# A change to a kernel

A Trainium2 kernel in raw Bass. Each change is traced through the code before it is run; then its result is given, and at the end why.

## The inputs

From the reference program:

~~~python
D_MODEL = 1024
BATCH = 1
SEQ = 256
DEPTH = 1
SB_HEADS = 8
SB_HEAD_DIM = 64
MLA_HEADS = 8
QK_NOPE_DIM = 64
QK_ROPE_DIM = 32
V_HEAD_DIM = 64
Q_LORA_RANK = 256
KV_LORA_RANK = 128
SB_WIDTH = SB_HEADS * SB_HEAD_DIM
MLA_WIDTH = MLA_HEADS * V_HEAD_DIM
D_MIX = SB_WIDTH + MLA_WIDTH
IN_COLS = 3 * SB_WIDTH + Q_LORA_RANK + KV_LORA_RANK + QK_ROPE_DIM
D_FF = 2816
CONV_WIDTH = 3
PLE_DIM = 256
Q_BLOCK = 128
ROPE_THETA = 10000.0
NORM_EPS = 1e-6
MAX_POS_OFFSET = 4096
CHUNK = 64
D_MIX_2 = D_MODEL
C_CONV = D_MIX_2 // 4
CONV_WIDTH_2 = 31
N_HEADS = 8
HEAD_DIM = 64
D_ATT = N_HEADS * HEAD_DIM
D_Q_LAT = 256
D_KV_LAT = 128
IDX_HEADS = 8
IDX_DIM = 64
TOPK_MAX = 256
C_POOL = D_MIX_2 // 4
POOL_WINDOWS = (2, 4, 8, 16)
POOL_GROUP = C_POOL // 4
N_GROUPS = 4
EXPERTS_PER_GROUP = 8
N_EXPERTS = N_GROUPS * EXPERTS_PER_GROUP
D_EXPERT = 512
MOE_BLOCK = 128
EPS = 1e-6
IN_SPLITS = (C_CONV, C_CONV, D_Q_LAT, D_KV_LAT, IDX_HEADS * IDX_DIM, IDX_DIM, IDX_HEADS, C_POOL)
def setup_inputs(seed=0):
    out = dict(first_inputs(seed))
    for name, value in second_inputs(seed + 1).items():
        if name != "x":
            out[name + "_2"] = value
    return out
def setup_inputs(seed=0):
    import zlib
    import numpy as np
    out = dict(_drawn_inputs(seed))
    spreads = {}
    factors = {'conv_b': 6.183,
     'g_ple_gate': 5.526,
     'b_ple_gate': 8.0,
     'norm1_g_2': 8.0,
     'conv_b_2': 52.749,
     'conv_ln_g_2': 8.0,
     'conv_ln_b_2': 50.986,
     'q_norm_g_2': 8.0,
     'kv_norm_g_2': 8.0,
     'w_uq_2': 3.159,
     'w_uk_2': 3.061,
     'pool_scale_2': 5.623,
     'norm2_g_2': 5.33,
     'router_g_b_2': 8.0,
     'router_e_b_2': 8.0}
    for name, (base, spread) in spreads.items():
        noise = np.random.default_rng([zlib.crc32(name.encode()), seed]).standard_normal(out[name].shape)
        drawn = base * np.exp(spread * noise) if base else spread * noise
        out[name] = __import__('jax').numpy.asarray(drawn.astype(out[name].dtype))
    for name, factor in factors.items():
        out[name] = (out[name] * factor).astype(out[name].dtype)
    return out
~~~

## The kernel

This version passes the check below. Parts that the changes do not touch are left out, as marked.

~~~python
import math
import itertools
import concourse.bass as bass
from concourse import mybir
from contextlib import ExitStack
import numpy as np
F32 = mybir.dt.float32
F32R = mybir.dt.float32r
I32 = mybir.dt.int32
ALU = mybir.AluOpType
ACT = mybir.ActivationFunctionType
AX = mybir.AxisListType
S = 256
NE = 32
GROUPS = NE // 4
RING = 7
# ... lines 17 to 25 left out
COLS = [
    ("g_q_lat", 2), ("g_kv_lat", 1), ("g_grp", 8), ("g_post_mix", 8), ("g_pre_ffn", 8),
    ("conv_w", 132), ("conv_b", 44), ("g_post_ffn", 8), ("g_ple_gate", 8), ("b_ple_gate", 8), ("g_post_ple", 8),
    ("c", 8), ("mod_b", 48), ("norm1_g", 8), ("conv_k2", 62), ("conv_b2", 2), ("ln_g", 2), ("ln_b", 2),
# ... lines 30 to 32 left out
NCOLS = 0
for _n, _c in COLS:
    COL[_n] = (NCOLS, _c)
    NCOLS += _c
CONSTS = [("ident", 128), ("ntri", 128), ("ones", 128), ("freq", 1), ("sign", 1), ("rev", 16), ("iota", 32), ("rcount", 512)]
CON = {}
NCON = 0
# ... lines 40 to 58 stand in the diff
        self.sem, self.step, self.value, self.final, self.at = sem, step, 0, 0, {}
    def __getitem__(self, key):
        return (self.sem, self.at[key]) if key in self.at or Program.counted else None
class Issue:
    def __init__(self, ins):
        self.ins = ins
    def then_inc(self, signal, *key):
        signal.value += signal.step
        signal.at[key[0] if len(key) == 1 else key] = signal.value
        if self.ins is not None:
            self.ins.then_inc(signal.sem, signal.step)
        return (signal.sem, signal.value)
class Program:
# ... lines 72 to 74 left out
    def wait_ge(self, *marks):
        for mark in marks:
            if mark is None:
                continue
            sem, value = mark
            if value > self.passed.get(id(sem), 0):
                self.passed[id(sem)] = value
                if self.e is not None:
                    self.e.wait_ge(sem, value)
# ... lines 84 to 87 left out
    def activation(self, o, i, f, **kw):
        return Issue(self.e and self.e.activation(o, i, f, **kw))
    def copy(self, o, i, scale=1.0):
        return Issue(self.e and self.e.activation(o, i, ACT.Copy, scale=scale))
# ... lines 92 to 95 left out
    def tensor_tensor(self, o, a, b, op):
        return Issue(self.e and self.e.tensor_tensor(o, a, b, op))
# ... lines 98 to 116 left out
    def products_sum(self, o, a, b, total):
        return Issue(self.e and self.e.tensor_tensor_reduce(out=o, in0=a, in1=b, scale=1.0, scalar=0.0, op0=ALU.mult, op1=ALU.add,
                                                            accum_out=total))
    def dma_start(self, o, i):
        return Issue(self.e and self.e.dma_start(o, i))
def build(nc, A, out):
    with ExitStack() as ctx:
# ... lines 124 to 135 left out
        hT = sb("hT", [128, 2048])
        sq = sb("sq", [128, 2048])
        yT = sb("yT", [128, 2048])
        with nc.sbuf_tensor("fr", [128, 17408], F32R) as fr:
            pass
        ar = sb("ar", [128, 17408])
        cols = sb("cols", [128, NCOLS])
        con = sb("con", [128, NCON])
# ... lines 144 to 146 left out
        misc = sb("misc", [128, 304])
# ... lines 148 to 152 left out
        pe_in, act_in, dve_in, pool_in = signals("in")
        pe_stick, act_stick, dve_stick, pool_stick = signals("stick")
        pe_lat, act_lat, dve_lat, pool_lat = signals("lat")
        pe_mod, act_mod, dve_mod, pool_mod = signals("mod")
        pe_soft, act_soft, dve_soft, pool_soft = signals("soft")
        pe_wo, act_wo, dve_wo, pool_wo = signals("wo")
        pe_joint, act_joint, dve_joint, pool_joint = signals("joint")
        pe_up, act_up, dve_up, pool_up = signals("up")
# ... lines 161 to 163 left out
        pe_conv, act_conv, dve_conv, pool_conv = signals("conv")
        pe_out2, act_out2, dve_out2, pool_out2 = signals("out2")
        pe_route, act_route, dve_route, pool_route = signals("route")
        pe_exp, act_exp, dve_exp, pool_exp = signals("exp")
# ... lines 168 to 174 stand in the diff
        over_in = [Signal(sem(f"over_ring{i}"), 16) for i in range(RING)]
        over_stored = Signal(sem("over_stored"), 16)
        def slot(name, j):
            i = PLACE[name, j]
            return ring[:, i * SLOT:(i + 1) * SLOT]
        def loaded(name, j, half=0):
            j = RUN_OF[j] if name == "exps" else j
            return ring_in[PLACE[name, j]][name, j, half]
        def expert_rows(j):
            n = RUNS.get(RUN_OF[j], 1)
            o = (j - RUN_OF[j]) * SLOT
            if n == 1:
                return A["exps"][[i for i in range(3 * NE) if RUN_OF[i] not in RUNS].index(j)]
            return A[f"exps{n}"][[i for i in RUNS if RUNS[i] == n].index(RUN_OF[j])][:, o:o + SLOT]
        def expert_run(j):
            n = RUNS[j]
            return A[f"exps{n}"][[i for i in RUNS if RUNS[i] == n].index(j)]
        def col(name, k=0, n=1):
            o = COL[name][0] + k
            return cols[:, o:o + n]
        def cn(name):
            o, n = CON[name]
            return con[:, o:o + n]
        def tile(buf, k, o=0):
            return buf[:, o + k * S:o + (k + 1) * S]
        def bank(b, lo=0, hi=512):
# ... lines 201 to 214 left out
        eps, nones = misc[:, 0:1], misc[:, 128:256]
# ... lines 216 to 221 left out
        oT, lat = hT, yT
        pos_i = ar[:, 15360:15360 + S].bitcast(I32)
        rx0 = ar[:, rxo:rxo + S]
        x_hi, x_lo = fr[:, qm:qm + 2048], fr_r[:, 0:2048]
        cm = yT[:, 1536:1920]
        cmv = by(cm, 128)[:, 0:3:2, :]
        rcol, silu_c, mod, small = misc[:, 4:6], misc[:, 8:16], misc[:, 256:304], misc[:, 16:48]
# ... lines 229 to 237 left out
        def part(name, k):
            j, step, n = part_src[name]
            buf = part_place[part_at[name, k]]
            return slot("win", j)[:, step * k:step * k + n], buf[:, 0:n], buf[:, 512:512 + n]
        OX, OW = (0, 2048), [4096, 5120] + [7680 + 1024 * k for k in range(6)]
        WO_ORDER = [(0, 0), (0, 1), (0, 2), (0, 3), (1, 0), (1, 1), (1, 2), (1, 3)] + [(n, k) for n in range(2) for k in range(4, 8)]
        def wo_part(n, k):
# ... lines 245 to 251 stand in the diff
        def weight_place(n):
            buf, o = (fr, WP + 1024 * (n % 4)) if n % 4 < 2 else (fr_h, 1024 * (n % 4 - 2))
            return buf[:, o:o + 512], buf[:, o + 512:o + 1024]
        def conv_place(j, part_):
# ... lines 256 to 262 left out
        pT, eT, brow, pH = 0, 512, 2560, 3584
        GX, GW = (4096, 6144), [8192 + 1024 * k for k in range(6)] + [WP, WP + 1024]
        ZB = {(0, 0): 0, (1, 0): 7, (0, 1): 6, (1, 1): 1}
        def ple_parts(q):
            s, r = slot("wple", 0), fr_slots[PLACE["wple", 0]]
# ... lines 268 to 278 left out
        ut = misc[:, 128:256]
# ... lines 280 to 282 left out
        ki, wit, wi = ar[:, kiT:kiT + S], ar[64:72, wiT:wiT + S], misc[:, 80:96]
# ... lines 284 to 298 left out
        sums = ar[:, 768:1024]
# ... lines 300 to 392 left out
        def tensor(pe):
            def column_sums(b, squares):
                n = len(squares)
                for k, (x, ready) in enumerate(squares):
                    q = 32 * (k % 4)
                    pe.wait_ge(ready)
                    t = pe.matmul(ps[q:q + 32, b, 0:S], ones[:, 0:32], x, k < 4, k >= n - 4)
                return t
# ... lines 401 to 445 left out
            column_sums(0, [(tile(sq, k), act_in["sq", k // 4]) for k in range(8)]).then_inc(pe_in, "sums")
# ... lines 447 to 593 left out
            def values(kind, i, pbuf, v, *ready):
# ... lines 595 to 620 left out
            def out_products(js, n, ks):
                for k, j in itertools.product(ks, js):
# ... lines 623 to 627 left out
                    pe.wait_ge(dve_wo["x_lo", k])
# ... lines 629 to 633 left out
            pe.wait_ge(dve_mod["mod", 0])
            column_sums(5, [(tile(sq, k), act_wo["osq", k // 2]) for k in range(4)]).then_inc(pe_wo, "sums", 1)
            mod_total(1)
            out_products(range(2), 1, range(1))
            pe.wait_ge(act_wo["sums", 1])
# ... lines 639 to 643 left out
            def to_features(name, TB, tokens=(0, 1), apart=False):
                for j in tokens:
                    pe.wait_ge(dve_joint[name, "dg", j], dve_joint[name, "mt", j, 1])
                    for k in range(8):
# ... lines 648 to 650 left out
                        if k % 2:
                            t.then_inc(pe_joint, name, "turn", j, k // 2)
            def token_sums(name, b, *free):
                pe.wait_ge(*free)
                column_sums(b, [(tile(sq, k), act_joint[name, "xsq", k // 2]) for k in range(8)]).then_inc(pe_joint, name, "sums")
            def token_columns(name, b):
                pe.wait_ge(act_joint[name, "sums"])
                for j in range(2):
                    t = pe.matmul(ps[:, b, S + j:S + j + 1], sd[:, 0, 128 * j:128 * j + 128], ones[:, 0:1], True, True)
                t.then_inc(pe_joint, name, "cols")
            pe.wait_ge(act_wo["o", 1])
            to_features("mix", (6, 7, 0, 1))
            for j in range(11):
                for k in range(8):
                    wh, wl = weight_place(8 * j + k)
                    pe.wait_ge((pool_up if ("lo", j, k) in POOL_UP else dve_up)["lo", j, k])
                    xh, xl = tile(fr, k, XH), tile(fr, k, XL)
                    if j == 0:
                        pe.wait_ge(act_up["x_hi", k])
                    for m in range(4):
                        if k == 0 and m % 2 == 0:
                            pe.wait_ge(*((dve_up["conv", j - 2, m // 2],) if j > 1 else
                                         (dve_joint["mix", "x", 7],) if j else (dve_mod["mod", 1], act_wo["root", 1])))
# ... lines 674 to 678 left out
                    if j == 0:
                        pe.wait_ge(dve_up["x_lo", k])
                        for m in range(4):
                            o, c = half(up_bank(j, m // 2), m % 2), slice(128 * m, 128 * m + 128)
# ... lines 683 to 689 stand in the diff
                        pe.wait_ge(dve_joint["mix", "rrecip"])
                        turned_over(3, misc[:, 118:120]).then_inc(pe_joint, "mix", "over")
            def down(f, j, n):
                wh, wl = weight_place(DOWN_ORDER.index((f, n)))
                fh, fl = (fr[:, o + S * f + 128 * j:o + S * f + 128 * j + 128] for o in (FH, FL))
                o = bank(DB[j, n])
                pe.wait_ge(dve_down["lo", f, n], pool_up["f_lo", f // 2])
                if f == 0:
                    pe.wait_ge(act_joint["mix", "rroot"], dve_joint["mix", "row"])
# ... lines 699 to 720 left out
            def gate(j, n, k):
# ... lines 722 to 724 left out
                pe.wait_ge((pool_gate if ("lo", n, k) in POOL_GATE else dve_gate)["lo", n, k], dve_gate["x_lo", k])
# ... lines 726 to 936 left out
            square_columns(tile(sq, 3), False).then_inc(pe_route, "cols")
# ... lines 938 to 979 left out
            for g in range(GROUPS):
                x0 = 1024 * (g % 2)
# ... lines 982 to 1066 left out
        def scalar(act):
# ... lines 1068 to 1085 left out
            act.wait_ge(pe_in["sums"])
            act.copy(sd[:, 0, :], half(0, 0)).then_inc(act_in, "sums")
            act.wait_ge(pe_in["total"], dve_in["eps"])
            row_root(sd[:, 0, :], half(0, 1), 32 * 1024).then_inc(act_in, "root")
            for i, dst in enumerate((sinT, cosT)):
                act.wait_ge(dve_in["angle", i])
# ... lines 1092 to 1099 left out
            def stick_logs(i):
                a, l = pair(sA, i), pair(sB, i)
                act.wait_ge(pe_stick["z", i], pe_stick["sums", i - 2] if i > 1 else None)
# ... lines 1103 to 1107 left out
            def stick_exp(i):
                act.wait_ge(pe_stick["sums", i], pe_stick["values", i - 2] if i > 1 else None)
                act.activation(as2(pair(wT, i)), two(2 * (i % 2)), ACT.Exp).then_inc(act_stick, "w", i)
            def stick_out(p):
                act.wait_ge(pe_stick["values", 2 * p + 1])
# ... lines 1113 to 1115 left out
            act.wait_ge(landed["con"]["all"], dve_stick["nones"])
# ... lines 1117 to 1137 left out
            stick_exp(1)
            for k in range(5, 8):
                act.wait_ge(pe_lat["v", k - 5])
                rounded("v", k, act_lat)
# ... lines 1142 to 1147 stand in the diff
            act.tables("natural_log_exp_and_others")
            stick_logs(2)
            stick_logs(3)
            def query_top(i):
# ... lines 1152 to 1174 left out
            def turned(kind, i, p):
                act.wait_ge(pe_soft[kind, "turn", i], pe_soft[kind, "values", i - 2] if i > 1 else None)
                act.copy(as2(p), two(2 * (i % 2))).then_inc(act_soft, kind, "turned", i)
            def out_rounded(n, k):
                src, hi, _ = wo_part(n, k)
                act.wait_ge(loaded("wo", n), pe_soft["mla", "scores", 3])
# ... lines 1181 to 1184 left out
            def out_input(k):
                act.wait_ge(dve_wo["norm", k])
                act.copy(tile(fr, k, OX[0]), tile(hT, k)).then_inc(act_wo, "x_hi", k)
            def mla_out(p):
                o = oT[:, 1024 + 512 * p:1536 + 512 * p]
                act.wait_ge(pe_soft["mla", "values", 2 * p + 1])
# ... lines 1191 to 1193 left out
            def group_sums(g):
                act.wait_ge(pe_wo["sums", g])
                act.copy(sd[:, g, :], half(5 if g else 7, 0)).then_inc(act_wo, "sums", g)
# ... lines 1197 to 1233 left out
            def up_rounded(j, k):
                act.wait_ge(loaded("wup", j), pe_up[(8 * j + k - 4) // 8, (k - 4) % 8] if 8 * j + k > 3 else None)
                weight_rounded(8 * j + k, slot("wup", j)[:, 512 * k:512 * k + 512], act_up, "hi", j, k)
            def token_square(name, j, n, src):
                i = 2 * j + n
                act.activation(sq[:, 512 * i:512 * i + 512], src, ACT.Square, accum_out=partial[:, i:i + 1]).then_inc(act_joint, name, "sq", j, n)
            def token_root(name, j):
                act.wait_ge(dve_joint[name, "total", j])
                row_root(fac[:, 2 + j:3 + j], fac[:, j:j + 1], 1024).then_inc(act_joint, name, "root", j)
            def x_squares(name):
                for i in range(4):
                    act.wait_ge(dve_joint[name, "x", 2 * i + 1])
                    act.activation(sq[:, i * 512:(i + 1) * 512], xT[:, i * 512:(i + 1) * 512], ACT.Square).then_inc(act_joint, name, "xsq", i)
            def joint_row(name, b, c):
                act.wait_ge(pe_joint[name, "sums"])
                act.copy(sd[:, 0, :], half(b, 0)).then_inc(act_joint, name, "sums")
                act.wait_ge(pe_joint[name, "cols"])
                row_root(misc[:, c:c + 2], ps[:, b, S:S + 2], 32 * 1024).then_inc(act_joint, name, "rroot")
            up_rounded(0, 0)
            up_rounded(0, 1)
            for n in range(2):
                for j in range(2):
                    act.wait_ge(pe_wo[j, n, 7])
                    token_square("mix", j, n, bank(2 * j + n))
                    if n:
                        token_root("mix", j)
            up_rounded(0, 2)
            up_rounded(0, 3)
            def up_input(k):
                act.wait_ge(dve_joint["mix", "x", k])
                act.copy(tile(fr, k, XH), tile(xT, k), col("g_pre_ffn", k)).then_inc(act_up, "x_hi", k)
            for i in range(4):
                up_input(2 * i)
                if i == 3:
                    up_rounded(0, 6)
                up_input(2 * i + 1)
                if i == 3:
                    up_rounded(0, 7)
                act.activation(sq[:, i * 512:(i + 1) * 512], xT[:, i * 512:(i + 1) * 512], ACT.Square).then_inc(act_joint, "mix", "xsq", i)
                if i in (1, 2):
# ... lines 1274 to 1284 stand in the diff
                for i in range(2):
                    f = 2 * j + i + 22 * p
                    act.activation(conv_place(j, p)[:, S * i:S * i + S], half(up_bank(j, p), i), ACT.Identity, scale=col("conv_w", 88 + f),
                                   bias=col("conv_b", f)).then_inc(act_up, "base", j, p, i)
            def conv_step(j, step):
                if step == 3:
                    conv_base(j, 0)
                elif step == 4:
                    conv_base(j, 1)
                elif step == 5:
                    act.wait_ge(dve_up["conv", j, 0])
                    act.activation(conv_place(j, 0), conv_place(j, 0), ACT.Gelu_apprx_tanh).then_inc(act_up, "gelu", j)
                elif step == 9:
# ... lines 1298 to 1316 stand in the diff
                if i == 1:
# ... lines 1318 to 1323 stand in the diff
                    w, hi, _ = ple_parts((i - 30) // 3)
                    act.wait_ge(loaded("wple", 0))
                    act.copy(hi, w).then_inc(act_gate, "ple", (i - 30) // 3)
                if i == 27:
                    p, hi, _ = p_parts()
                    act.wait_ge(landed["p"]["all"])
# ... lines 1330 to 1340 left out
            def gate_rounded(n, k):
                src, hi, _ = gate_part(n, k)
                act.wait_ge(loaded("wgate", n), pe_gate[1, 0, k] if n else pe_down[21, 1, 1])
                act.copy(hi, src).then_inc(act_gate, "hi", n, k)
            def gate_input(k):
                act.wait_ge(dve_joint["ffn", "x", k])
                act.copy(tile(fr, k, GX[0]), tile(xT, k), col("g_ple_gate", k)).then_inc(act_gate, "x_hi", k)
# ... lines 1348 to 1367 left out
            for n in range(2):
                for j in range(2):
# ... lines 1370 to 1373 left out
                    if n and j:
                        act.activation(misc[:, 2:3], eps, ACT.Sqrt).then_inc(act_gate, "tables")
# ... lines 1376 to 1472 left out
                act.activation(tile(sq, k % 4) if k else sums, tile(xT, k), ACT.Square).then_inc(act_out2, "xsq", k)
# ... lines 1474 to 1522 left out
        def vector(dve):
# ... lines 1524 to 1526 left out
                dve.tensor_tensor(lo, src, hi.bitcast(F32), ALU.subtract).then_inc(signal, "lo", name, k)
            dve.memset(misc[:, 0:1], EPS).then_inc(dve_in, "eps")
            dve.memset(yT[:, 0:256], 0.0).then_inc(dve_in, "zeros")
            for i in range(2):
                for k in range(4 * i, 4 * i + 4):
                    dve.wait_ge(landed[("x0", "x0", "x2", "x2", "x4", "x4", "x4", "x4")[k]]["all"])
                    dve.tensor_scalar(tile(hT, k), tile(xT, k), g_pre_mix[:, k:k + 1], None, ALU.mult).then_inc(dve_in, "h", k)
                for k in range(4 * i, 4 * i + 4):
                    dve.wait_ge(act_in["x_hi", k])
                    dve.tensor_tensor(tile(x_lo, k), tile(hT, k), tile(x_hi, k).bitcast(F32), ALU.subtract).then_inc(dve_in, "x_lo", k)
            pf, kk = ar[R2, rt:rt + S], ar[R2, rt + S:rt + 2 * S]
            dve.wait_ge(landed["pos"]["all"])
            t = dve.tensor_copy(pf, pos_i[R2, :]).then_inc(dve_in, "pos")
            dve.wait_ge(t, landed["con"]["all"])
            t = dve.tensor_scalar(pf, pf, con[R2, CON["freq"][0]:CON["freq"][0] + 1], None, ALU.mult).then_inc(dve_in, "freq")
            for i, (add, dst) in enumerate(((0.0, sinT), (0.25, cosT))):
                o = ar[R2, dst:dst + S]
                dve.wait_ge(t)
                t = dve.tensor_scalar(kk, pf, 1.0 / (2 * math.pi), add, ALU.mult, ALU.add).then_inc(dve_in, "turns", i)
                dve.wait_ge(t)
                t = dve.tensor_scalar(kk, kk, MAGIC, MAGIC, ALU.add, ALU.subtract).then_inc(dve_in, "whole", i)
                dve.wait_ge(t)
                t = dve.scalar_tensor_tensor(o, kk, -C1, pf, ALU.mult, ALU.add).then_inc(dve_in, "less1", i)
                dve.wait_ge(t)
                t = dve.scalar_tensor_tensor(o, kk, -C2, o, ALU.mult, ALU.add).then_inc(dve_in, "less2", i)
                dve.wait_ge(t)
                t = dve.scalar_tensor_tensor(o, kk, -C3, o, ALU.mult, ALU.add).then_inc(dve_in, "less3", i)
                dve.wait_ge(t)
                t = dve.tensor_scalar(o, o, add * 2 * math.pi, 3.1415925, ALU.add, ALU.min).then_inc(dve_in, "below", i)
                dve.wait_ge(t)
                t = dve.tensor_scalar(o, o, -3.1415925, None, ALU.max).then_inc(dve_in, "angle", i)
            for k in range(6):
                rest(dve_in, "k", k, act_in["hi", "k", k])
            dve.wait_ge(act_in["root"])
            dve.reciprocal(rx0, sd[:, 0, :]).then_inc(dve_in, "rx")
            dve.wait_ge(pe_in["q", 7], dve_in["rx"])
            for j in range(2):
                o = ar[:, qT + 512 * j:qT + 512 * j + 512]
                dve.scalar_tensor_tensor(by(o, S), by(bank(4 + j), S), 0.125, wide(rx0, 2), ALU.mult, ALU.mult).then_inc(dve_in, "q", j)
            o = ar[R2, sinT:sinT + S]
            dve.wait_ge(act_in["table", 0])
            dve.tensor_scalar(o, o, con[R2, CON["sign"][0]:CON["sign"][0] + 1], None, ALU.mult).then_inc(dve_in, "sin")
            for k in range(6, 8):
                rest(dve_in, "k", k, act_in["hi", "k", k])
# ... lines 1571 to 1573 left out
            dve.tensor_scalar(rcol, ps[:, 1, 0:2], 1.0 / 128, None, ALU.mult).then_inc(dve_in, "rcol")
            for k in range(3, 5):
                rest(dve_lat, "lat", k, act_lat["hi", "lat", k])
            for j in range(2):
                o = ar[:, kT + 512 * j:kT + 512 * (j + 1)]
                dve.wait_ge(pe_in["k", 7, 2 * j])
# ... lines 1580 to 1585 stand in the diff
                dve.scalar_tensor_tensor(l, two(2 * (i % 2)), 0.0, l, ALU.max, ALU.add).then_inc(dve_stick, "soft", i)
            stick_soft(0)
            stick_soft(1)
# ... lines 1589 to 1601 left out
            dve.wait_ge(pe_lat["lat", 7], act_in["table", 1], dve_in["sin"])
# ... lines 1603 to 1611 left out
                dve.wait_ge(act_lat["root", i])
                dve.reciprocal(rb[:, i, :], sd[:, i, :]).then_inc(dve_lat, "r", i)
            dve.wait_ge(dve_lat["r", 0], landed["cols"]["all"])
            for k in range(2):
# ... lines 1616 to 1621 stand in the diff
            x2 = by(ar[R, o:o + 512], S)
            cb = ar[R, cosT:cosT + S].rearrange("p (o t) -> p o t", o=1).broadcast_to([32, 2, S])
            sb_ = ar[RS, sinT:sinT + S].rearrange("p (o t) -> p o t", o=1).broadcast_to([32, 2, S])
            for i in range(4):
# ... lines 1626 to 1630 left out
                t = dve.tensor_tensor(x2, by(ps[RS, b, :], S), sb_, ALU.mult).then_inc(dve_lat, "q_sin", i)
                dve.wait_ge(t)
                dve.tensor_tensor(x1, x1, x2, ALU.add).then_inc(dve_lat, "qm", i)
# ... lines 1634 to 1654 left out
            def mod_sum(s):
                j = (6, 8, 10)[s]
                dve.wait_ge(pe_mod["slot", j], pe_mod["slot", j + 1], pe_mod["total", s - 1] if s else None)
                dve.tensor_copy(ar[:, modp:modp + 512], bank(4 if s else 5)).then_inc(dve_mod, "sum", s)
            def mod_total(s):
# ... lines 1660 to 1662 left out
                dve.wait_ge(pe_mod["total", s], dve_mod["mod", 1] if s == 2 else None)
                dve.tensor_tensor(o, turned, mb, ALU.add).then_inc(dve_mod, "mod", s)
# ... lines 1665 to 1667 left out
                dve.tensor_tensor(lo, src, hi.bitcast(F32), ALU.subtract).then_inc(dve_wo, "lo", n, k)
            def out_input(k):
                hi, lo = (tile(fr, k, o) for o in OX)
                dve.wait_ge(act_wo["x_hi", k])
                dve.tensor_tensor(lo, tile(hT, k), hi.bitcast(F32), ALU.subtract).then_inc(dve_wo, "x_lo", k)
# ... lines 1673 to 1719 left out
            def token_copy(name, j, n, src, *free):
                i = 2 * j + n
                dve.wait_ge(act_joint[name, "sq", j, n], *free)
                dve.tensor_copy(mt[:, 512 * i:512 * i + 512], src).then_inc(dve_joint, name, "mt", j, n)
            def token_total(name, j):
                dve.wait_ge(act_joint[name, "sq", j, 1])
                dve.tensor_tensor(fac[:, j:j + 1], partial[:, 2 * j:2 * j + 1], partial[:, 2 * j + 1:2 * j + 2], ALU.add).then_inc(
                    dve_joint, name, "total", j)
            def token_diagonal(name, j):
                dve.wait_ge(act_joint[name, "root", j])
# ... lines 1730 to 1739 left out
            def add_turned(name, k, b, gain):
                x = tile(xT, k)
                dve.wait_ge(pe_joint[name, "turn", 0, k // 2], pe_joint[name, "turn", 1, k // 2])
                dve.scalar_tensor_tensor(x, half(b, k % 2), gain, x, ALU.mult, ALU.add).then_inc(dve_joint, name, "x", k)
            def joint_row(name, c):
                dve.wait_ge(act_joint[name, "rroot"])
                dve.reciprocal(misc[:, c + 2:c + 4], misc[:, c:c + 2]).then_inc(dve_joint, name, "rrecip")
            tokens_leave("mix", {(j, n): 2 * j + n for j in range(2) for n in range(2)})
            def input_rest(k):
                dve.wait_ge(act_up["x_hi", k])
                dve.scalar_tensor_tensor(tile(fr, k, XL), tile(xT, k), col("g_pre_ffn", k), tile(fr, k, XH).bitcast(F32),
                                         ALU.mult, ALU.subtract).then_inc(dve_up, "x_lo", k)
            def normed(j, p):
                u = by(bank(up_bank(j, p)), S)
                dve.wait_ge(pe_up[j, 7], dve_joint["mix", "row"])
                dve.tensor_tensor(u, u, wide(rb[:, 1, :], 2), ALU.mult).then_inc(dve_up, "normed", j, p)
            def up_rest(j, k):
                if ("lo", j, k) not in POOL_UP:
                    hi, lo = weight_place(8 * j + k)
                    dve.wait_ge(act_up["hi", j, k])
                    dve.tensor_tensor(lo, slot("wup", j)[:, 512 * k:512 * k + 512], hi.bitcast(F32), ALU.subtract).then_inc(dve_up, "lo", j, k)
            for k in range(9):
                if k < 8:
# ... lines 1763 to 1780 stand in the diff
                    y, u = conv_place(j, p)[:, S * i:S * i + S], half(up_bank(j, p), i)
                    dve.wait_ge(*((act_up["base", j, p, 1], dve_up["normed", j, p]) if d == 1 else (dve_up["tap", j, p, i],)))
# ... lines 1783 to 1812 stand in the diff
                dve.tensor_tensor(lo, down_src(f, n), hi.bitcast(F32), ALU.subtract).then_inc(dve_down, "lo", f, n)
                if i in DOWN_COLUMNS:
                    mod_column(4 + DOWN_COLUMNS.index(i))
# ... lines 1816 to 1818 left out
                if i > 5 and i % 2 == 0:
                    conv_step(10, i // 2 - 1)
            tokens_leave("ffn", DB, pool_up["f_lo", 10])
            def gate_input(k):
                hi, lo = (tile(fr, k, o) for o in GX)
                dve.wait_ge(act_gate["x_hi", k])
                dve.scalar_tensor_tensor(lo, tile(xT, k), col("g_ple_gate", k), hi.bitcast(F32), ALU.mult, ALU.subtract).then_inc(dve_gate, "x_lo", k)
            for k in range(8):
                add_turned("ffn", k, k // 2, col("g_post_ffn", k))
# ... lines 1828 to 1835 left out
                dve.tensor_tensor(lo, src, hi.bitcast(F32), ALU.subtract).then_inc(dve_gate, "lo", 1, k)
            def add_turned_tokens(j, k):
                x = tile(xT, k)[:, 128 * j:128 * j + 128]
                b, o = ((6, 7, 0, 1)[k // 2], 128 * (k % 2)) if j else ((2, 3)[k // 4], 128 * (k % 4))
                dve.wait_ge(pe_joint["ple", "turn", j, k // 2 if j else k // 2 | 1])
                dve.scalar_tensor_tensor(x, bank(b, o, o + 128), col("g_post_ple", k), x, ALU.mult, ALU.add).then_inc(
                    dve_joint, "ple", *(("x", k) if j else ("first", k)))
            for n in range(2):
                for j in range(2):
                    i = 2 * j + n
                    y, g = mt[:, 512 * i:512 * i + 512], ar[:, eT + 512 * i:eT + 512 * i + 512]
                    dve.wait_ge(pe_gate[j, n, 7], dve_joint["ffn", "rrecip"], landed["brow"]["all"], pe_joint["ffn", "turn", 1, 3])
# ... lines 1848 to 1864 left out
                dve.tensor_tensor(lo, src, hi.bitcast(F32), ALU.subtract).then_inc(dve_in2, "lo", j, k)
# ... lines 1866 to 1889 left out
                    dve.tensor_tensor(lo, src, hi.bitcast(F32), ALU.subtract).then_inc(dve_in2, "lo", 2)
# ... lines 1891 to 2076 left out
        def gpsimd(pool):
# ... lines 2078 to 2080 left out
            def spread_cond(i, t, *free):
# ... lines 2082 to 2084 left out
                pool.wait_ge(t, act_mod["silu"])
# ... lines 2086 to 2109 left out
            def conv_step(j, step, t):
                g, v = conv_place(j, 0), conv_place(j, 1)
                if step == 8:
                    pool.wait_ge(t, act_up["gelu", j], dve_up["conv", j, 1])
                    t = pool.tensor_tensor(g, g, v, ALU.mult).then_inc(pool_up, "f", j)
                elif step == 9:
# ... lines 2116 to 2127 stand in the diff
                        t = rest(pool_up, ("lo", j, k), slot("wup", j)[:, 512 * k:512 * k + 512], *weight_place(8 * j + k), t,
                                 act_up["hi", j, k])
                    if j > 1 and k == 0:
                        t = conv_step(j - 2, 9, t)
                t = conv_step(j - 1, 8, t)
            t = conv_step(9, 9, t)
            for step in (8, 9):
                t = conv_step(10, step, t)
# ... lines 2136 to 2149 left out
            pool.wait_ge(t, loaded("wsm2", 0))
# ... lines 2151 to 2153 left out
            pool.wait_ge(t, dve_mod["mod", 2])
# ... lines 2155 to 2168 left out
            for lo, src, c in ((0, p2, 0), (64, p4, 0), (0, p8, 1), (64, p16, 1)):
                o = CON["rcount"][0] + S * c
                pool.wait_ge(t, landed["rcount"]["all"])
                t = pool.tensor_tensor(ar[lo:lo + 64, pmx + S * c:pmx + S * c + S], ar[lo:lo + 64, src + 16:src + 272],
                                       con[lo:lo + 64, o:o + S], ALU.mult).then_inc(pool_conv, "mean", c)
# ... lines 2174 to 2179 left out
            for k in range(1, 7):
                pool.wait_ge(t, act_out2["xsq", k], act_out2["xsq", 0])
                t = pool.tensor_tensor(sums, sums, tile(sq, k % 4), ALU.add).then_inc(pool_out2, "squares", k)
# ... lines 2183 to 2187 left out
        def used(name, j, half=1):
# ... lines 2189 to 2196 left out
            return {
                ("win", 1): (pe_in["k", 7, 2],), ("win", 3): (pe_lat["lat", 7],), ("win", 2): (pe_lat["v7", 1],), ("wqkv", 0): (pe_lat["vm", 1],),
                ("wo", 0): (dve_wo["lo", 0, 7], pool_wo["lo", 0, 5]), ("wo", 1): (dve_wo["lo", 1, 6], pool_wo["lo", 1, 7]),
# ... lines 2200 to 2203 left out
        def sync(sp):
            for n, o, i in (("x0", xg[:, 0:520], A["xg"][:, 0:520]),
                            ("w0", ring[:, 0:512], A["win"][0][:, 0:512]), ("w1", ring[:, 512:1024], A["win"][0][:, 512:1024]),
                            ("x2", xg[:, 520:1032], A["xg"][:, 520:1032]), ("w2", ring[:, 1024:2048], A["win"][0][:, 1024:2048]),
                            ("x4", xg[:, 1032:2056], A["xg"][:, 1032:2056]), ("w4", ring[:, 2048:3072], A["win"][0][:, 2048:3072]),
                            ("w6", ring[:, 3072:4096], A["win"][0][:, 3072:4096]), ("cols", cols[:, :], A["cols"]),
                            ("con", con[:, 0:rco], A["con"][:, 0:rco]), ("pos", pos_i, A["pos"])):
                sp.dma_start(o, i).then_inc(landed[n], "all")
            def ring_load(name, j):
                n = {("win", 3): 3584, ("wqkv", 0): 3072, ("wdown", 5): 2048, ("wple", 0): 2048, ("win2", 3): 2048,
                     ("wsm2", 0): 3104}.get((name, j), SLOT)
                if name == "exps" and j in (12, 13, 14):
                    for h in range(2):
                        if (j, h) == (12, 0):
                            sp.wait_ge(pe_route["tokens", 3], act_out2["xsq", 7])
                        else:
                            sp.wait_ge(*used("exps", *{(12, 1): (0, 0), (13, 0): (0, 1), (13, 1): (4, 0), (14, 0): (4, 1), (14, 1): (1, 0)}[j, h]))
                        sp.dma_start(half_place(j, h), expert_rows(j)[:, 2048 * h:2048 * h + 2048]).then_inc(landed[f"half{j}" + "ab"[h]], "all")
                    return
                if name == "exps" and j in RUNS:
                    for i in range(j, j + RUNS[j]):
                        sp.wait_ge(*used(*BEFORE[name, i]))
                    if j == 21:
                        sp.wait_ge(*used("exps", 14))
                    o = PLACE[name, j] * SLOT
                    sp.dma_start(ring[:, o:o + RUNS[j] * SLOT], expert_run(j)).then_inc(ring_in[PLACE[name, j]], name, j, 0)
                    return
                if name == "exps":
# ... lines 2232 to 2238 stand in the diff
                if (name, j) == ("win", 1):
                    n = 2048
                    sp.dma_start(slot(name, j)[:, 0:n], A[name][j][:, 0:n]).then_inc(ring_in[PLACE[name, j]], name, j, 0)
                    sp.dma_start(slot(name, j)[:, n:SLOT], A[name][j][:, n:SLOT]).then_inc(landed["k4"], "all")
                    return
                sp.dma_start(slot(name, j)[:, 0:n], A[name][j][:, 0:n]).then_inc(ring_in[PLACE[name, j]], name, j, 0)
            def more_load(j, name, *free, places=(0, 8)):
                lo = 0
                sp.wait_ge(*free)
                for i, o in enumerate(more[j]):
                    n = o.shape[1]
                    if places[0] <= i < places[1]:
                        sp.dma_start(o, expert_rows(j)[:, lo:lo + n]).then_inc(landed[name], "all")
                    lo += n
            for name, j in STREAM[:-2]:
                if name == "exps" and RUN_OF[j] < j:
                    continue
                if (name, j) == ("wple", 0):
                    sp.wait_ge(pe_up[10, 7])
                    sp.dma_start(ar[:, pT:pT + 512], A["pT"]).then_inc(landed["p"], "all")
                    sp.dma_start(ar[:, brow:brow + 1024], A["brow"]).then_inc(landed["brow"], "all")
# ... lines 2260 to 2268 stand in the diff
                    more_load(8, "more8", dve_in2["mask"], pool_conv["pm"], places=(0, 2))
                    more_load(6, "more6", pe_out2["pool", 1], pe_out2["rbias"], pe_conv["vd", 1], dve_conv["tap", 30, 1], pool_conv["pm"],
                              pool_conv["rwg"], dve_out2["rbias"], places=(0, 1))
                    more_load(6, "more6", places=(2, 5))
                    more_load(7, "more7", pe_soft["dsa", "scores", 3], places=(0, 1))
                    more_load(6, "more6", places=(5, 6))
                    more_load(7, "more7", pe_soft["dsa", "values", 3], act_out2["at", 0], act_out2["at", 1], act_out2["pool", 1], places=(1, 2))
# ... lines 2276 to 2278 left out
                elif (name, j) == ("exps", 16):
                    for i in (17, 18):
                        more_load(i, f"again{i}", *used("exps", i - 9))
            j = 12 * END + 10
            sp.wait_ge(*used(*BEFORE["exps", j]))
            for i, lo, n in ((2, 0, 2048), (3, 2048, 2048), (4, 4096, 2048), (5, 6144, 1024), (6, 7168, 1024)):
                if i == 4:
                    j = 12 * END + 11
                    sp.wait_ge(*used(*BEFORE["exps", j]))
                o, lo = last_place(i), lo % SLOT
                sp.dma_start(ring[:, o:o + n], expert_rows(j)[:, lo:lo + n]).then_inc(landed[f"last{i - 2}"], "all")
            for j in range(2):
                sp.wait_ge(act_end["out", j], dve_end["out", j])
                sp.dma_start(out[:, 1024 * j:1024 * j + 1024], sq[:, 1024 * j:1024 * j + 1024]).then_inc(stored, "out", j)
# ... lines 2293 to 2306 left out
        def over_sync(sp):
            for ex in range(NE):
                for s in range(12):
                    n = 12 * ex + s
                    sp.wait_ge(over_pe[("slot",) + divmod(n - RING, 12)] if n >= RING else None)
                    o = SLOT * (n % RING)
                    sp.dma_start(ring[:, o:o + SLOT], expert_rows(12 * (ex // 4) + s)).then_inc(over_in[n % RING], ex, s)
            for j in range(2):
                sp.wait_ge(over_dve["out", j, 0], over_dve["out", j, 1])
                sp.dma_start(out[:, 1024 * j:1024 * j + 1024], sq[:, 1024 * j:1024 * j + 1024]).then_inc(over_stored, "all")
# ... lines 2317 to 2412 left out
        engines = ((tensor, over_tensor), (scalar, over_scalar), (vector, over_vector), (gpsimd, None), (sync, over_sync))
# ... lines 2414 to 2476 left out
def lay_out(I):
# ... lines 2478 to 2481 left out
    A = {}
# ... lines 2483 to 2549 left out
        lo = 64 * (g % 2)
# ... lines 2551 to 2582 left out
~~~

## The check

Each version is built for the chip and then run in the instruction-level simulator with its race detector on. The run must end, and the outputs must be finite and agree with the reference within bounds. A version can fail by a data race, a semaphore race, a deadlock, NaN or inf, wrong values, a read of memory that it has not written, or a refusal by the build. The simulator fills memory that was never written with NaN and refuses most reads of bytes that still belong to an earlier tile.

## Change 1, to the kernel above

~~~diff
--- before.py
+++ after.py
@@ -40,19 +40,19 @@
 for _n, _c in CONSTS:
     CON[_n] = (NCON, _c)
     NCON += _c
-STREAM = ([("win", 1), ("win", 3), ("win", 2), ("wqkv", 0)] + [("modw", j) for j in range(4, 10)] + [("wo", 0), ("wo", 1)]
-          + [("wup", j) for j in range(7)] + [("modw", 0)] + [("wup", j) for j in range(7, 11)]
+STREAM = ([("win", 1), ("win", 3), ("win", 2), ("wqkv", 0), ("modw", 0)] + [("modw", j) for j in range(4, 10)] + [("wo", 0), ("wo", 1)]
+          + [("wup", j) for j in range(11)]
           + [("wdown", 0), ("modw", 1), ("wdown", 1), ("wdown", 2), ("modw", 2), ("wdown", 3), ("modw", 3), ("wdown", 4), ("wdown", 5)]
           + [("wple", 0), ("wgate", 0), ("modw", 10), ("wgate", 1), ("modw", 11)] + [("win2", j) for j in range(4)] + [("wsm2", 0), ("wout2", 0), ("wout2", 1)]
           + [("exps", j) for j in (0, 4, 1, 5, 2, 10, 11, 12, 13, 14, 15, 16)] + [("exps", j) for j in range(19, 96)])
-PLACE = dict(zip(STREAM, itertools.chain((1, 2, 3, 5, 6), itertools.cycle(range(RING)))))
+PLACE = dict(zip(STREAM, itertools.chain((1, 2, 3, 5, 6, 0, 1, 2, 3, 4, 6, 5, 0, 1, 2, 3, 4, 5, 6), itertools.cycle(range(RING)))))
 BEFORE = {x: y for i, x in enumerate(STREAM) for y in [z for z in STREAM[:i] if PLACE[z] == PLACE[x]][-1:]}
 RUNS = {19: 2}
 for _i in range(10):
     RUNS.update({21 + 7 * _i: 2, 23 + 7 * _i: 3, 26 + 7 * _i: 2})
 RUN_OF = {j: next((a for a in RUNS if a <= j < a + RUNS[a]), j) for j in range(3 * NE)}
 POOL_WO = {("lo", 0, 2), ("lo", 0, 5), ("lo", 1, 5), ("lo", 1, 7)}
-POOL_UP = {("lo", 0, k) for k in range(6)} | {("lo", j, k) for j in range(1, 11) for k in (3, 7)}
+POOL_UP = {("lo", 0, k) for k in range(7)} | {("lo", j, k) for j in range(1, 11) for k in (3, 7)}
 POOL_GATE = {("lo", 0, k) for k in range(8)} | {("lo", 1, k) for k in range(1, 8, 2)}
 class Signal:
     def __init__(self, sem, step=1):
@@ -168,7 +168,7 @@
         pe_end, act_end, dve_end, pool_end = signals("end")
         ring_in = [Signal(sem(f"ring{i}_in"), 16) for i in range(RING)]
         landed = {n: Signal(sem(f"{n}_in"), 16) for n in (
-            ["x0", "x2", "x4", "w0", "w1", "w2", "w4", "w6", "cols", "con", "rcount", "k4", "pos", "p", "brow", "crow"]
+            ["x0", "x2", "x4", "w0", "w1", "w2", "w4", "w6", "cols", "con", "rcount", "k4", "pos", "p", "brow", "crow", "early_crow"]
             + ["more3", "more6", "more7", "more8", "more9", "again17", "again18", "half12a", "half12b", "half13a", "half13b", "half14a", "half14b", "last0", "last1", "last2", "last3", "last4"])}
         stored = Signal(sem("stored"), 16)
         over_pe, over_act, over_dve = (Signal(sem(f"over_{e}")) for e in ("pe", "act", "dve"))
@@ -245,7 +245,6 @@
             o = OW[WO_ORDER.index((n, k)) % 8]
             return slot("wo", n)[:, 512 * k:512 * k + 512], fr[:, o:o + 512], fr[:, o + 512:o + 1024]
         XH, XL, FH, FL, WP = 0, 2048, 4096, 9728, 15360
-        crow = ar[:, 6656:7680]
         FB = (4, 5, 0, 1)
         DB = {(0, 0): 2, (0, 1): 3, (1, 0): 6, (1, 1): 7}
         partial, fac, mt, dg = misc[:, 56:60], misc[:, 72:78], yT, rb[:, 0, :]
@@ -683,7 +682,7 @@
                             t = pe.matmul(o, wh[:, c], xl, False, k == 7)
                     t.then_inc(pe_up, j, k)
                     if (j, k) == (0, 7):
-                        column_sums(2, [(tile(sq, i), pool_up["squares", i // 4]) for i in (0, 1, 4, 5)]).then_inc(pe_joint, "mix", "sums")
+                        token_sums("mix", 2)
                     if (j, k) == (1, 0):
                         token_columns("mix", 2)
                     if (j, k) == (1, 1):
@@ -1142,6 +1141,8 @@
             for i, dim in enumerate((256, 128)):
                 act.wait_ge(pe_lat["norm", i])
                 row_root(sd[:, i, :], half(4 + i, 0), dim).then_inc(act_lat, "root", i)
+            act.wait_ge(landed["early_crow"]["all"])
+            act.activation(sq[:, 0:1024], hT[:, 1024:2048], ACT.Silu).then_inc(act_mod, "crow", 0)
             act.wait_ge(pe_lat["v7", 1], dve_in["rcol"])
             for j in range(2):
                 act.copy(ar[:, vS + 512 * j:vS + 512 * (j + 1)], bank(7 - j), rcol[:, j:j + 1]).then_inc(act_lat, "v", j)
@@ -1274,11 +1275,13 @@
                     up_rounded(0, 3 + i)
             up_rounded(1, 0)
             up_rounded(1, 1)
+            up_rounded(1, 2)
+            up_rounded(1, 3)
             act.wait_ge(pe_joint["mix", "sums"])
             act.copy(sd[:, 0, :], half(2, 0)).then_inc(act_joint, "mix", "sums")
-            up_rounded(1, 2)
             act.wait_ge(pe_joint["mix", "cols"])
             row_root(misc[:, 116:118], ps[:, 2, S:S + 2], 32 * 1024).then_inc(act_joint, "mix", "rroot")
+            up_rounded(1, 4)
             act.activation(misc[:, 2:3], eps, ACT.Gelu_apprx_tanh).then_inc(act_up, "tables")
             def conv_base(j, p):
                 act.wait_ge(dve_up["normed", j, p], pool_up["f_lo", j - 2] if j > 1 else None)
@@ -1298,19 +1301,14 @@
                     act.wait_ge(pool_up["f", j])
                     act.copy(fr[:, FH + 512 * j:FH + 512 * j + 512], conv_place(j, 0)).then_inc(act_up, "f_hi", j)
             for j in range(1, 11):
-                for k in range(3 if j == 1 else 0, 8):
+                for k in range(5 if j == 1 else 0, 8):
                     up_rounded(j, k)
                     if j == 1:
-                        conv_step(0, k - 1)
+                        conv_step(0, k - 2)
                     else:
                         conv_step(j - 1, k)
                         if k == 1:
                             conv_step(j - 2, 9)
-                    if (j, k) == (4, 6):
-                        act.wait_ge(landed["crow"]["all"])
-                        act.activation(sq[:, 0:1024], crow, ACT.Silu).then_inc(act_mod, "crow")
-                    elif (j, k) == (5, 1):
-                        act.activation(misc[:, 2:3], eps, ACT.Gelu_apprx_tanh).then_inc(act_up, "again")
             for i, (f, n) in enumerate(DOWN_ORDER):
                 act.wait_ge(loaded("wdown", f // 4), pe_up[10, 4 + i] if i < 4 else pe_down[DOWN_ORDER[i - 4]])
                 weight_rounded(i, down_src(f, n), act_down, "hi", f, n)
@@ -1318,6 +1316,9 @@
                     conv_step(9, 9)
                 if i in (6, 8, 10, 18):
                     conv_step(10, {6: 3, 8: 4, 10: 5, 18: 9}[i])
+                if i == 10:
+                    act.wait_ge(landed["crow"]["all"])
+                    act.activation(sq[:, 0:1024], sq[:, 0:1024], ACT.Silu).then_inc(act_mod, "crow", 1)
                 if (f, n) == (11, 1):
                     act.activation(misc[:, 2:3], eps, ACT.Sqrt).then_inc(act_down, "tables")
                 if i in (30, 33, 36, 39):
@@ -1580,6 +1581,15 @@
                 dve.tensor_tensor(by(o, S), by(bank(6 + j), S), wide(rx0, 2), ALU.mult).then_inc(dve_in, "k", j)
             rest(dve_lat, "lat", 5, act_lat["hi", "lat", 5])
             dve.memset(nones, -1.0).then_inc(dve_stick, "nones")
+            def mod_column(i):
+                j, o = i // 4, 1024 * (i % 4)
+                dve.wait_ge(loaded("modw", j), act_mod["crow", int(i > 3)])
+                if i > 0:
+                    dve.wait_ge(dve_mod["column", i - 1])
+                t = dve.products_sum(sq[:, 1024:2048], slot("modw", j)[:, o:o + 1024], sq[:, 0:1024], mod[:, i:i + 1]).then_inc(dve_mod, "column", i)
+                if i == 15:
+                    dve.wait_ge(t)
+                    dve.tensor_tensor(mod[:, 0:16], mod[:, 0:16], col("mod_b", 0, 16), ALU.add).then_inc(dve_mod, "first")
             def stick_soft(i):
                 l = as2(pair(sB, i))
                 dve.wait_ge(act_stick["ln", i])
@@ -1616,6 +1626,8 @@
                 dve.scalar_tensor_tensor(tile(ar, k, qn), tile(lat, k), col("g_q_lat", k), rb[:, 0, :], ALU.mult, ALU.mult).then_inc(dve_lat, "qn", k)
             dve.wait_ge(dve_lat["r", 1])
             dve.scalar_tensor_tensor(ar[:, kvn:kvn + S], lat[:, 512:768], col("g_kv_lat"), rb[:, 1, :], ALU.mult, ALU.mult).then_inc(dve_lat, "kvn")
+            for i in range(4):
+                mod_column(i)
             stick_soft(2)
             stick_soft(3)
             o = rt + 2 * S
@@ -1763,18 +1775,8 @@
                     add_turned("mix", k, (6, 7, 0, 1)[k // 2], col("g_post_mix", k))
                 if k:
                     input_rest(k - 1)
-            for k in range(6, 8):
-                up_rest(0, k)
-            def mod_column(i):
-                j, o = i // 4, 1024 * (i % 4)
-                dve.wait_ge(loaded("modw", j), act_mod["crow"])
-                if i > 0:
-                    dve.wait_ge(dve_mod["column", i - 1])
-                t = dve.products_sum(sq[:, 1024:2048], slot("modw", j)[:, o:o + 1024], sq[:, 0:1024], mod[:, i:i + 1]).then_inc(dve_mod, "column", i)
-                if i == 15:
-                    dve.wait_ge(t)
-                    dve.tensor_tensor(mod[:, 0:16], mod[:, 0:16], col("mod_b", 0, 16), ALU.add).then_inc(dve_mod, "first")
-            DOWN_COLUMNS = range(7, 41, 3)
+            up_rest(0, 7)
+            DOWN_COLUMNS = (13, 15, 18, 20, 23, 25, 28, 30, 33, 35, 38, 40)
             def conv_tap(j, p, d):
                 for i in range(2):
                     f = 2 * j + i + 22 * p
@@ -1783,30 +1785,27 @@
                     dve.scalar_tensor_tensor(y[:, d:S], u[:, 0:S - d], col("conv_w", 44 * (2 - d) + f), y[:, d:S], ALU.mult, ALU.add).then_inc(
                         dve_up, *(("tap", j, p, i) if d == 1 else ("conv", j, p)))
             def conv_step(j, step):
-                if step == 2:
-                    conv_tap(j, 0, 1)
-                elif step == 3:
-                    conv_tap(j, 0, 2)
-                elif step == 4:
-                    conv_tap(j, 1, 1)
-                elif step == 5:
-                    conv_tap(j, 1, 2)
+                if 1 < step < 6:
+                    conv_tap(j, (step - 2) // 2, 1 + step % 2)
             for j in range(1, 11):
                 for k in range(8):
-                    if (j, k) != (1, 4):
+                    if (j, k) not in ((1, 4), (1, 5)):
                         up_rest(j, k)
                     if (j, k) == (1, 2):
                         joint_row("mix", 116)
+                        up_rest(1, 4)
                         dve.wait_ge(pe_joint["mix", "over"])
                         dve.tensor_copy(rb[:, 1, :], half(3, 0)).then_inc(dve_joint, "mix", "row")
                     if k == 2:
                         normed(j - 1, 0)
-                        if j == 1:
-                            up_rest(1, 4)
                         normed(j - 1, 1)
-                    conv_step(j - 1, k - (j == 1))
-                    if j > 6 and k == 7:
-                        mod_column(j - 7)
+                    if (j, k) == (1, 2):
+                        up_rest(1, 5)
+                    elif (j, k) == (1, 5):
+                        conv_step(0, 2)
+                        conv_step(0, 3)
+                    elif j > 1 or k > 5:
+                        conv_step(j - 1, k - 2 * (j == 1))
             for i, (f, n) in enumerate(DOWN_ORDER):
                 hi, lo = weight_place(i)
                 dve.wait_ge(act_down["hi", f, n])
@@ -2116,12 +2115,8 @@
                     hi, lo = (fr[:, o + 512 * j:o + 512 * j + 512] for o in (FH, FL))
                     t = rest(pool_up, ("f_lo", j), g, hi, lo, t, act_up["f_hi", j])
                 return t
-            for k in range(6):
+            for k in range(7):
                 t = rest(pool_up, ("lo", 0, k), slot("wup", 0)[:, 512 * k:512 * k + 512], *weight_place(k), t, act_up["hi", 0, k])
-            for i in range(2):
-                pool.wait_ge(t, act_joint["mix", "xsq", 2 * i + 1])
-                o = 1024 * i
-                t = pool.tensor_tensor(sq[:, o:o + 512], sq[:, o:o + 512], sq[:, o + 512:o + 1024], ALU.add).then_inc(pool_up, "squares", i)
             for j in range(1, 11):
                 for k in range(8):
                     if ("lo", j, k) in POOL_UP:
@@ -2232,7 +2227,7 @@
                     sp.wait_ge(*(used(*BEFORE[name, j])))
                     sp.dma_start(slot(name, j), expert_rows(j)).then_inc(ring_in[PLACE[name, j]], name, j, 0)
                     return
-                if (name, j) == ("modw", 5):
+                if (name, j) == ("modw", 4):
                     sp.wait_ge(pe_in["q", 7])
                 elif (name, j) in BEFORE:
                     sp.wait_ge(*used(*BEFORE[name, j]))
@@ -2260,9 +2255,12 @@
                 ring_load(name, j)
                 if (name, j) == ("wqkv", 0):
                     sp.dma_start(con[:, rco:rco + 512], A["con"][:, rco:rco + 512]).then_inc(landed["rcount"], "all")
-                if (name, j) == ("wup", 2):
-                    sp.wait_ge(pe_stick["values", 3])
-                    sp.dma_start(crow, A["crow"]).then_inc(landed["crow"], "all")
+                if (name, j) == ("modw", 4):
+                    sp.wait_ge(dve_in["x_lo", 7])
+                    sp.dma_start(hT[:, 1024:2048], A["crow"]).then_inc(landed["early_crow"], "all")
+                if (name, j) == ("wup", 6):
+                    sp.wait_ge(pe_joint["mix", "sums"])
+                    sp.dma_start(sq[:, 0:1024], A["crow"]).then_inc(landed["crow"], "all")
                 if (name, j) == ("exps", 5):
                     more_load(3, "more3", pe_conv["qu", 1], dve_in2["glu"])
                 elif (name, j) == ("exps", 2):
~~~

### Trace

1. Hunks in order.
 - `STREAM`: `("modw", 0)` moves from between wup 6 and wup 7 to right after `("wqkv", 0)`. `PLACE` gets an explicit 19-entry prefix. `POOL_UP` gains `("lo", 0, 6)`.
 - `landed` gains `early_crow`; the `crow` view of `ar` goes.
 - Tensor: the "mix" sums in bank 2 now come from `token_sums("mix", 2)`, eight squares.
 - Scalar: early Silu `hT[:, 1024:2048]` to `sq[:, 0:1024]`; up_rounded (1,2) to (1,4) reordered; `conv_step(0, k - 2)`; the old Silu moves to down trip i == 10, in place in `sq`.
 - Vector: `mod_column` moves up, columns 0 to 3 run after kvn; `DOWN_COLUMNS` has 12 explicit entries; conv steps of j == 1 shift.
 - Gpsimd: the pool adds of squares go, `lo 0 6` comes in.
 - Sync: the q 7 wait moves to modw 4; two crow loads, into `hT` and into `sq`.

2. Ring placement. The prefix has 19 entries and the stream's first 19 are win 1, 3, 2, wqkv, modw 0, modw 4 to 9, wo 0, wo 1, wup 0 to 5. Slots: win 1, 2, 3; wqkv 5; modw 0 at 6; modw 4 to 8 at 0, 1, 2, 3, 4; modw 9 at 6; wo 0 at 5; wo 1 at 0; wup 0 to 5 at 1 to 6. Then wup 6 is at 0 and wup 7 at 1. Index 24, wdown 0, had (24 − 5) % 7 = 5 and has (24 − 19) % 7 = 5, so everything from wup 7 on keeps its slot.

3. Is any slot filled before it is free? Slot 0 held win 0; modw 4 now goes there and carries `pe_in["q", 7]`, which modw 5 carried. Slot 6 is first filled by modw 0 with no wait, as a first use. Slot 4 has no `BEFORE` entry: modw 8 follows modw 7, which waits for win 2's `pe_lat["v7", 1]` in sync's order; formerly modw 9 followed modw 8 under that same wait. modw 9 waits for `used("modw", 0)`, whose lines are left out. The other waits follow `BEFORE`, and `loaded` looks up the slot's semaphore by key, so counts move with the slots.

4. Early crow. Sync waits `dve_in["x_lo", 7]`, then writes `hT[:, 1024:2048]`. The printed readers of `hT` there are ACT's x_hi and DVE's x_lo; x_lo 7 waits for x_hi 7, and DVE is strict FIFO by the Trainium skill's PSUM page. Next users: `oT = hT`, and `mla_out` writes 1024 and up, on ACT after the Silu on that queue, whose printed wait is `pe_soft` values. ACT waits `landed["early_crow"]` before reading. No unwritten byte is read there.

5. Is `sq` free when that Silu and columns 0 to 3 write it? ACT has waited `pe_in["sums"]`, after which PE's eight-tile read is done, and `pe_lat["norm", 1]` right before. DVE's scratch `sq[:, 1024:2048]` starts after `act_mod["crow", 0]`, so it inherits both.
 Who overwrites `sq[:, 0:1024]` next? The squares keyed `osq`, read by `column_sums(5, ...)`. For the MLA half these follow `pe_soft` values, downstream of stick and query work that DVE issues after column 3. The body of `stick_out` is left out, so whether `stick_out(0)` squares into `sq`, and where it sits against `stick_exp(2)`, is not visible. `stick_exp(2)` waits for `pe_stick["sums", 2]`, fed by `stick_soft(2)`, which stands after column 3 on DVE. No printed line shows a conflict.

6. Deadlock around the early columns? Column 0 waits for modw 0 (loaded fifth) and crow 0. Crow 0 waits for x_lo 7 on sync and, on ACT, for the lat norms, which need win 2 and the loads before it. No cycle appears. Each column waits for the one before, so scratch and `mod[:, i]` stay ordered.

7. Bank 2 sums. `column_sums` with n = 8 uses quadrants 32·(k % 4), start for k < 4, stop for k ≥ 4: two groups of two per quadrant, the shape of the first use in bank 0. The removed pool block carried `act_joint["mix", "xsq", ...]`; `token_sums` waits for the same mark at k // 2 = 0 to 3. xsq depends on x, which depends on the turns, which depend on `mt` having left the banks. ACT's reader waits `pe_joint["mix", "sums"]`.

8. The j == 1 pipeline by hand. up_rounded(1,2) waits pe_up[0,6], (1,3) waits pe_up[0,7]; both precede PE's sums. ACT copies sums; PE does (1,0), then the columns; ACT does rroot, then (1,4) on pe_up[1,0].
 DVE at k = 2: lo (1,2), reciprocal, lo (1,4), then `over`, which PE issues after (1,1), whose lo is done. Then normed 0 and 1, then lo (1,5), for which ACT waits pe_up[1,1]. ACT at k = 5 does base 0, at 6 base 1, at 7 gelu. DVE does steps 2 and 3 at k = 5, 4 at 6, 5 at 7. Gelu waits for conv (0, 0), already issued. Each of DVE's steps 2 to 5 occurs once; for j > 1 step k is as before.

9. `lo (0, 6)`: pool range(7) writes it after `act_up["hi", 0, 6]`; PE picks `pool_up` through `POOL_UP`; DVE does only (0,7). Key (0,6) has exactly one writer.

10. Second crow. After wup 6, sync waits `pe_joint["mix", "sums"]`, so PE has read all of `sq`, and ACT's squares precede that. The DMA fills `sq[:, 0:1024]`; ACT waits `landed["crow"]` at i = 10 and applies Silu in place; column 4 at i = 13 waits crow 1. Gelu of j = 10 comes just before that Silu in the same trip, so table order holds.

11. Late columns: 12 entries give 4 to 15. Column 7 falls at i = 20, and wdown 5, in modw 1's slot 6, is needed at i ≈ 40. Sync loads p after wdown 5, and ACT wants it at i = 27, past 20. Column 11 falls at 30 for modw 10; column 15 at 40 for modw 11. Each wait is met by an earlier trip.

12. Weighing. No printed line gives a fault. The riskiest access is the early crow through `hT` and `sq`; it is guarded by `sp.wait_ge(pe_in["q", 7])`, `sp.wait_ge(dve_in["x_lo", 7])`, `act.wait_ge(pe_in["sums"])`, the wait on `pe_lat["norm", 1]` and the wait on crow 0. The remaining doubt is where the hidden stick squares land, which would show as a data race. The forecast is a pass.

Verdict before the run: it passes the check (chance of passing: 73 in 100).

### Result

The version passed the check. It also gave the right result on a Trainium2 chip.

## Why change 1 passed

A near version failed with a data race:

~~~text
RaceCondition: Single-core race (core 0)
WRITE(hT) without proper synchronization with prior op READ(hT) which is DVE instruction #15, but this WRITE is only synchronized with DVE instructions through #14. The current op is SDMA packets on HWDGE queue of SP (qSPDynamicHW) engines 0,1,2,3,4,5,6,7,8,9,10,11,12,13,14,15 (#19 on engine 0).
Prior Instruction I-9338 : DVE TensorTensor wait:S[act_in]>=7 out=[dt.float32r@fr_4_set+1024:[[4096, 128], [1, 256]]] in=[dt.float32@hT_set+1024:[[2048, 128], [1, 256]], dt.float32@fr_set+8704:[[17408, 128], [1, 256]]] op=AluOpType.subtract  update:S[dve_in]++1
[cut]
~~~

From that version to this one:

~~~diff
--- before.py
+++ after.py
@@ -2257,4 +2257,5 @@
                     sp.dma_start(con[:, rco:rco + 512], A["con"][:, rco:rco + 512]).then_inc(landed["rcount"], "all")
                 if (name, j) == ("modw", 4):
+                    sp.wait_ge(dve_in["x_lo", 7])
                     sp.dma_start(hT[:, 1024:2048], A["crow"]).then_inc(landed["early_crow"], "all")
                 if (name, j) == ("wup", 6):
~~~

The place that could most easily have broken is the early load `sp.dma_start(hT[:, 1024:2048], A["crow"])`. It overwrites tiles 4 to 7 of `hT` (256 columns each), which DVE still reads for `x_lo`.

The line added from the near version is `sp.wait_ge(dve_in["x_lo", 7])`. Counting `dve_in` increments: eps 1, zeros 2, h 0–3 are 3–6, x_lo 0–3 are 7–10, h 4–7 are 11–14, x_lo 4–7 are 15–18. The wait is therefore for 18.

Without it, the message names the pair: the SP queue's write of `hT` against DVE instruction #15, a subtract reading `hT_set+1024`, which is x_lo 4. The DMA was ordered only through #14, h 7. That order likely came from `sp.wait_ge(pe_in["q", 7])` before modw 4, which evidently did not reach the x_lo subtracts of tiles 4 to 7; the PE lines are left out.

The rule, from the message: a DMA issued from SP may overwrite a buffer only once the waits that SP has passed cover every earlier compute reader of it. The Trainium skill's DMA page adds that semaphore waits happen on the issuing sequencer before dispatch, so SP's wait orders the load. ACT's read of `early_crow` has its own wait. What the near version would do on a chip is not run.

The trace in hindsight. Step 4 decided it: it named the wait on `x_lo` 7 as the guard of the overwritten `hT` half.

Two statements are false. Step 4 says "The printed readers of `hT` there are ACT's x_hi and DVE's x_lo"; the early ACT x_hi lines are left out, and the printed ACT copy from `hT` is the later `out_input`. Step 7 says "two groups of two per quadrant"; with n = 8, `32 * (k % 4)` gives each quadrant one group of two matmuls.

Steps 3 (`used("modw", 0)`), 5 (`stick_out`) and 11 (`DOWN_ORDER`) rested on left-out lines. The pass settles the step 5 doubt about the squares in `sq` for the simulator, and the correct chip result agrees.

To carry over. When a load is moved into a buffer that an earlier phase still uses, count the last reader's semaphore value and check that the issuing queue waits for it; a wait on another engine's later mark need not cover that reader.
